# A change to a kernel

A Trainium2 kernel in Tile for eight cores. Each change is traced through the code before it is run; then its result is given, and at the end why.

## The inputs

From the reference program:

~~~python
D_MODEL = 1024
BATCH = 1
SEQ = 1024
DEPTH = 1
N_BRANCH = 4
MIX = D_MODEL // 4
ML_HEADS = 4
ML_DH = MIX // ML_HEADS
ML_CHUNK = 64
GLA_HEADS = 4
GLA_DH = MIX // GLA_HEADS
GLA_RANK = 16
GLA_TAU = 16.0
GLA_CHUNK = 16
CONF_WIDTH = 31
SC_WIDTH = 3
FFN_WIDTH = 3
FFN_HIDDEN = ((8 * D_MODEL // 3 + 255) // 256) * 256
EPS = 1e-6
IN_SPLITS = (
    ("ml_q", MIX), ("ml_k", MIX), ("ml_v", MIX), ("ml_o", MIX),
    ("ml_i", ML_HEADS), ("ml_f", ML_HEADS),
    ("gla_q", MIX), ("gla_k", MIX), ("gla_v", MIX), ("gla_r", MIX), ("gla_a", GLA_RANK),
    ("conf", 2 * MIX),
    ("sc", 3 * MIX),
    ("gate", N_BRANCH * D_MODEL),
)
IN_WIDTH = sum(w for _, w in IN_SPLITS)
kernel_name = "hybrid_gated_mlstm_gla_conformer_shortconv_block"
_drawn_inputs = setup_float32
def setup_float32(seed: int = 0) -> dict:
    key = jax.random.key(0)
    keys = list(jax.random.split(key, 40))
    def nrm(shape, scale):
        return jax.random.normal(keys.pop(), shape, jnp.float32) * scale
    L = DEPTH
    D = D_MODEL
    return {
        "x": nrm((BATCH, SEQ, D), 1.0),
        "c": nrm((BATCH, D), 1.0),
        "ada_w": nrm((L, D, 6 * D), 0.5 * D ** -0.5),
        "ada_b": nrm((L, 6 * D), 0.02),
        "tm_pre_g": 1.0 + nrm((L, D), 0.05),
        "tm_post_g": 1.0 + nrm((L, D), 0.05),
        "cm_pre_g": 1.0 + nrm((L, D), 0.05),
        "cm_post_g": 1.0 + nrm((L, D), 0.05),
        "w_in": nrm((L, D, IN_WIDTH), D ** -0.5),
        "ml_i_bias": nrm((L, ML_HEADS), 0.1),
        "ml_f_bias": 3.0 + nrm((L, ML_HEADS), 0.5),
        "ml_norm_g": 1.0 + nrm((L, MIX), 0.05),
        "w_ml_out": nrm((L, MIX, D), MIX ** -0.5),
        "gla_w_a2": nrm((L, GLA_RANK, MIX), GLA_RANK ** -0.5),
        "gla_a_bias": nrm((L, MIX), 0.1),
        "gla_norm_g": 1.0 + nrm((L, MIX), 0.05),
        "w_gla_out": nrm((L, MIX, D), MIX ** -0.5),
        "conf_dw_w": nrm((L, CONF_WIDTH, MIX), CONF_WIDTH ** -0.5),
        "conf_dw_b": nrm((L, MIX), 0.02),
        "conf_ln_g": 1.0 + nrm((L, MIX), 0.05),
        "conf_ln_b": nrm((L, MIX), 0.02),
        "w_conf_out": nrm((L, MIX, D), MIX ** -0.5),
        "conf_out_b": nrm((L, D), 0.02),
        "sc_dw_w": nrm((L, SC_WIDTH, MIX), SC_WIDTH ** -0.5),
        "w_sc_out": nrm((L, MIX, D), MIX ** -0.5),
        "merge_gate_b": nrm((L, N_BRANCH * D), 0.02),
        "w_o": nrm((L, D, D), D ** -0.5),
        "ffn_w_up": nrm((L, D, 2 * FFN_HIDDEN), D ** -0.5),
        "ffn_dw_w": nrm((L, FFN_WIDTH, 2 * FFN_HIDDEN), FFN_WIDTH ** -0.5),
        "ffn_w_down": nrm((L, FFN_HIDDEN, D), FFN_HIDDEN ** -0.5),
    }
def setup_float32(seed=0):
    import zlib
    import numpy as np
    out = dict(_drawn_inputs(seed))
    spreads = {}
    factors = {'tm_post_g': 3.828,
     'cm_pre_g': 2.903,
     'cm_post_g': 3.894,
     'ml_i_bias': 64.0,
     'ml_norm_g': 8.0,
     'gla_a_bias': 8.0,
     'gla_norm_g': 8.0,
     'conf_dw_b': 8.0,
     'conf_ln_g': 8.0,
     'conf_ln_b': 40.845,
     'conf_out_b': 29.215,
     'merge_gate_b': 8.0}
    for name, (base, spread) in spreads.items():
        noise = np.random.default_rng([zlib.crc32(name.encode()), seed]).standard_normal(out[name].shape)
        drawn = base * np.exp(spread * noise) if base else spread * noise
        out[name] = __import__('jax').numpy.asarray(drawn.astype(out[name].dtype))
    for name, factor in factors.items():
        out[name] = (out[name] * factor).astype(out[name].dtype)
    return out
def setup_inputs():
    return {k: jnp.asarray(v).astype(jnp.bfloat16) for k, v in setup_float32(0).items()}
~~~

## The kernel

This version passes the check below. Parts that the changes do not touch are left out, as marked.

~~~python
import numpy as np
import ml_dtypes
import concourse.bass as bass
import concourse.tile as tile
from concourse import mybir
from concourse import replica_groups as rgm
from concourse.libnrt import PhysicalAddress
BF = mybir.dt.bfloat16
F = mybir.dt.float32
I16 = mybir.dt.int16
A = mybir.ActivationFunctionType
O = mybir.AluOpType
X = mybir.AxisListType.X
ds = bass.ds
G8 = [list(range(8))]
EPS = 1e-6
NEG = -1e30
HW = 352
def input_shard_spec():
    return {
        "x": (None, ("core_a", "core_b", "hbm"), None),
        "c": (None, ("core_a", "core_b", "hbm")),
        "ada_w": (None, ("core_a", "core_b", "hbm"), None),
    }
# ... lines 25 to 45 left out
def kernel(tc, ins, outs):
    nc = tc.nc
    V, S, P, T = nc.vector, nc.scalar, nc.gpsimd, nc.tensor
# ... lines 49 to 54 left out
    with tc.sbuf_pool(name="sb", bufs=1) as sb, tc.psum_pool(name="ps", bufs=1) as ps:
        def psum(shape, dt, tag, bufs, name):
            return ps.tile(shape, dt, tag=tag, bufs=bufs, name=name)
        def mm(shape, name, dt=F):
            return psum(shape, dt, "mm", 4, name)
        def sm(shape, name, dt=F):
            return psum(shape, dt, "sm", 4, name)
        def t_(shape, dt, name, **k):
            return sb.tile(shape, dt, name=name, **k)
        live = []
        cap_now = [3.3]
        def ld(out, in_, cost=0.0, q=None, cap=None):
            cap = cap or cap_now[0]
            d = (q or nc.sync).dma_start(out=out, in_=in_)
            if cost:
                tot = 0.0
                for prev, c_ in reversed(live):
                    tot += c_
                    if tot >= cap:
                        tc.add_manual_dep(d.ins, prev.ins.name,
                                          mybir.DependencyInfo(mybir.DependencyClass.Sync, mybir.DependencyReason.DATA),
                                          reason="bounded DMA backlog")
                        break
                live.append((d, cost))
            return d
        def v128(name):
            return ins[name][0, :].rearrange("(r c) -> r c", c=128)
# ... lines 82 to 88 left out
        wg = [t_([128, 8, 128], BF, f"wg{b}") for b in range(4)]
        x_own = t_([128, 1024], BF, "x_own")
# ... lines 91 to 110 left out
        cob = t_([128, 1024], BF, "cob")
        ada_r = t_([128, 4096], BF, "ada_r", tag="w_up_s")
        ident, ones, negm = cb[:, 0, :], cb[:, 1, :], cb[:, 2, :]
        ndexp, ones4, d4 = cf[:, 0:512], cf[:, 512:640], cf[:, 640:644]
        oneh, ngm, nj0 = co[:, 0:8], co[:, 8:16], co[:, 16:24]
        def load_w1(j, cap=None):
            for k in (0, 4):
                ld(w1[j][:, k:k + 4], w_in[:, k:k + 4, ds(offs[j], 128)], 0.75, cap=cap)
        def load_wg(b):
            for k in (0, 4):
                ld(wg[b][:, k:k + 4], w_in[:, k:k + 4, ds(pid * 128 + 3352 + 1024 * b, 128)], 0.75)
        def row(r0, n, src, q=None):
            ld(R3[r0:r0 + n, :], src, q=q)
        ld(R1[0:6, :], ins["sc_dw_w"][0, :, :].rearrange("k (r c) -> (k r) c", c=128))
# ... lines 125 to 137 left out
        for r0, nm in ((34, "gla_norm_g"), (40, "conf_ln_g"), (42, "conf_ln_b")):
            row(r0, 2, v128(nm), q=P)
        on1 = t_([128, 128], F, "on1")
        epsh = t_([128, 8], F, "epsh")
# ... lines 142 to 156 left out
        keep = tc.keep_in_program_order
        keep(S.preload_act_table_set("natural_log_exp_and_others"))
        def a2a(dst, src, pat="R p S f -> S p R f"):
            with tc.collective(replica_groups=G8, shared_outs=[dst], sems=1) as cc:
                inc = cc.remote_dma_broadcast_einops(dst, src, remote_sem=cc.sems[0], rearrange=pat)
                cc.wait_inc(cc.sems[0], inc, acquire=[dst])
        def ag(dst, src):
            with tc.collective(replica_groups=G8, shared_outs=[dst], sems=1) as cc:
                inc = cc.remote_dma_broadcast_einops(dst, src, remote_sem=cc.sems[0], repeat="R p f -> S p R f")
                cc.wait_inc(cc.sems[0], inc, acquire=[dst])
        ET = mybir.EngineType
        with tc.manual_schedule(engines={ET.PE, ET.Activation, ET.DVE, ET.Pool}):
# ... lines 169 to 192 left out
            def mod_mm(w, n, name):
                pm = sm([128, 32], "pm" + name)
                for i in range(n):
                    T.matmul(pm[:, i:i + 1], w[:, 128 * i:128 * i + 128], cs[:], start=True, stop=True)
                mine = t_([128, n], F, "mm" + name)
                V.tensor_copy(mine[:], pm[:, 0:n])
                ev = t_([128, 8, n], F, "me" + name)
                res = t_([128, n], F, "mr" + name)
                def fin(bias):
                    V.tensor_reduce(out=res[:], in_=ev[:].rearrange("p r i -> p i r"), axis=X, op=O.add)
                    V.tensor_tensor(out=res[:], in0=res[:], in1=bias, op=O.add)
                return res, ev, mine, fin
            px = [mm([128, 4, 128], "px", BF) for _ in range(2)]
            def px_tr(i):
                for k in range(4):
                    T.transpose(px[i][:, k, :], xs[:, 512 * i + 128 * k:512 * i + 128 * k + 128], ident)
# ... lines 209 to 212 left out
            def to_cols(R, n, name):
                v = t_([128, n], F, name)
                pv = sm([128, n], "pv", BF)
                T.transpose(pv[:], R[0:n, :], ident[0:n, 0:n])
                V.tensor_copy(v[:], pv[:])
                return v
# ... lines 219 to 225 left out
            with tc.collective(replica_groups=G8, shared_outs=[ev_t[:]] + dsts, sems=5) as cc:
                incs = [cc.remote_dma_broadcast_einops(ev_t[:], mine_t[:], remote_sem=cc.sems[4], repeat="R p f -> S p R f")]
                for c in range(4):
# ... lines 229 to 234 left out
                    incs.append(cc.remote_dma_broadcast_einops(dsts[c], src, remote_sem=cc.sems[c], repeat="R p f -> S p R f"))
                cc.wait_inc(cc.sems[4], incs[0], acquire=[ev_t[:]])
                for c in range(4):
                    cc.wait_inc(cc.sems[c], incs[c + 1], acquire=[dsts[c]])
            row(38, 2, v128("conf_dw_b"))
            row(32, 2, v128("ml_norm_g"))
# ... lines 241 to 278 left out
            def diag(eng, i0):
                eng.tensor_tensor(out=dg[:, i0:i0 + 4, :], in0=ident.unsqueeze(1).to_broadcast([128, 4, 128]),
                                  in1=cw[:, i0:i0 + 4].unsqueeze(2).to_broadcast([128, 4, 128]), op=O.mult)
            for i0 in range(0, 28, 4):
                diag(P, i0)
            def modulate(k):
                o = hT[:, k // 2, :, k % 2, :]
                V.tensor_scalar(out=o, in0=o, scalar1=G1[:, k:k + 1], scalar2=SH1[:, k:k + 1], op0=O.mult, op1=O.add)
# ... lines 287 to 311 left out
            def load_dn(j, tag):
                r0, r1 = ((0, 128), (128, 256), (256, 352))[j]
                w = t_([128, 8, 1024], BF, f"w_dn{j}", tag=tag)
                for s4 in range(8):
                    ld(w[0:r1 - r0, s4], dn_d[r0:r1, s4, :], 0.8)
                w_dn.append(w)
            def proj(w, h, name, k0=0, k1=8, p_=None):
                p_ = p_ or mm([128, 512], name)
                for kt in range(k0, k1):
                    T.matmul(toks(p_), w[:, kt, :], hT[:, kt // 2, 4 * h:4 * h + 4, kt % 2, :], start=kt == 0, stop=kt == 7)
                return p_
            def toks(p_):
                return p_[:].rearrange("p (s t) -> p s t", s=4)
            gs = [t_([128, 8, 128], BF, f"gs{i}") for i in range(4)]
            gr = [t_([128, 8, 128], BF, f"gr{i}") for i in range(4)]
            def gate(b, h):
                return proj(wg[b], h, "p2")
            def gate_fin(b, h, p2):
                S.activation(gs[b][:, 4 * h:4 * h + 4, :], toks(p2), A.Tanh, scale=0.5, bias=hv[:, b:b + 1])
            def a2a_many(pairs):
                with tc.collective(replica_groups=G8, shared_outs=[d[:] for d, _, _ in pairs], sems=len(pairs)) as cc:
                    incs = []
                    for i, (d, s_, kind) in enumerate(pairs):
                        kw = {"rearrange": "R p S f -> S p R f"} if kind else {"repeat": "R p f -> S p R f"}
                        incs.append(cc.remote_dma_broadcast_einops(d[:], s_[:], remote_sem=cc.sems[i], **kw))
                    for i, (d, _, _) in enumerate(pairs):
                        cc.wait_inc(cc.sems[i], incs[i], acquire=[d[:]])
            prow = sm([128, 128], "prow")
            for kt in range(8):
# ... lines 341 to 349 left out
            pAB = [mm([128, 512], "p1") for _ in range(4)]
            def ab_step(k0, k1, js=(0, 1)):
                for kt in range(k0, k1):
                    if 0 in js and kt in (2, 3):
                        modulate(kt)
                    for i in [2 * j + h for j in js for h in range(2)]:
                        proj(w1[i // 2], i % 2, "p1", kt, kt + 1, pAB[i])
# ... lines 357 to 422 left out
            def decay(i):
                n = 32 * (i + 1)
                V.tensor_tensor(out=D3[:, :, o3[i]:o3[i] + n], in0=bg[:, :, n - 1:n].to_broadcast([128, 2, n]), in1=bg[:, :, 0:n], op=O.subtract)
# ... lines 426 to 432 left out
            PW = t_([128, 4, 128], BF, "PW")
# ... lines 434 to 470 left out
            pg_ = payb[:, 130:258].rearrange("p (a e) -> p a e", a=2)
            S.activation(sC[:, 4:8, 32:160], toks(p21), A.Copy)
            S.activation(sC[:, 5:8, 0:32], toks(p21)[:, 0:3, 96:128], A.Copy)
            p30 = proj(wg[3], 0, "p2", 0, 4)
            pSt = sm([128, 2, 130], "pSt")
            for a in range(2):
                T.matmul(pSt[:, a, :], ktm[:, 128 * a:128 * a + 128], vw[:, 2 * a:2 * a + 2, :], start=True, stop=True)
            V.tensor_copy(pm_[0:64], pSt[0:64, :, 0:65])
            V.tensor_copy(pm_[64:128], pSt[64:128, :, 65:130])
# ... lines 480 to 482 left out
            for a in range(2):
                T.transpose(pTg[:, 2 + a, :], kB[:, a, 192:320], ident)
            kdt = t_([128, 2, 128], BF, "kdt")
            V.tensor_copy(kdt[:], pTg[:, 2:4, :])
            V.tensor_copy(vtg[:], pTg[:, 0:2, :].rearrange("p a c -> p (a c)"))
            proj(wg[3], 0, "p2", 4, 8, p30)
            pSg = sm([128, 2, 128], "pSg")
            for a in range(2):
                T.matmul(pSg[:, a, :], kdt[:, a, :], vtg[:, 128 * a:128 * a + 128], start=True, stop=True)
            V.tensor_copy(pg_[0:64], pSg[0:64, :, 0:64])
            S.activation(pg_[64:128], pSg[64:128, :, 64:128], A.Copy)
            st = t_([128, 8, 140], F, "st", tag="la")
            a2a_many([(rC, sC, 1), (st, pay, 0)])
# ... lines 496 to 509 left out
            for g in range(2):
                for k in range(0, 8, 2):
                    ld(w_up[:, k:k + 2, g, :], up_d[:, k:k + 2, ds(pid * HW + 2816 * g, HW)], 0.55)
            gate_fin(3, 0, p30)
            gate_fin(3, 1, p31)
            V.tensor_scalar(out=qzg[0:64, :, 0, :], in0=rB[0:64, 0:2, :], scalar1=0.125, scalar2=None, op0=O.mult)
            V.tensor_scalar(out=qzg[64:128, :, 1, :], in0=rB[64:128, 0:2, :], scalar1=0.125, scalar2=None, op0=O.mult)
            a2a_many([(gr[3], gs[3], 1), (ev_r, mine_r, 0)])
            pQ = sm([128, 2, 2, 128], "pQ")
            for a in range(2):
                T.matmul(pQ[:, a], rA[:, 2 + a, :], qzm[:, a], start=True, stop=True)
            pS2 = sm([128, 8], "pS2")
            T.matmul(pS2[:, 0:4], bl, d4, start=True, stop=True)
            T.matmul(pS2[:, 4:8], ml_, d4, start=True, stop=True)
            colv = t_([128, 8], F, "colv")
# ... lines 525 to 571 left out
            GM = t_([128, 10, 8], F, "GM")
# ... lines 573 to 581 left out
            L = t_([128, 6, 8], F, "Lw")
# ... lines 583 to 603 left out
            def prods(eng, c0, n, w_, j0, j1):
                nj = j1 - j0
                eng.tensor_tensor(out=prod[:, j0:j1, c0:c0 + 2 * n].rearrange("p j (a e) -> p j a e", a=2),
                                  in0=stb[:, j0:j1, c0:c0 + 2 * n].rearrange("p j (a e) -> p j a e", a=2),
                                  in1=w_[:, :, j0:j1].rearrange("p a j -> p j a").unsqueeze(3).to_broadcast([128, nj, 2, n]), op=O.mult)
# ... lines 609 to 621 left out
            def conv(i):
                for k in range(31):
                    T.matmul(pc[:, i, :], dg[:, 6 + 2 * k + i, :], cu[:, i, 2 + k:130 + k], start=k == 0, stop=k == 30)
# ... lines 625 to 635 left out
            V.tensor_tensor(out=Gc[:], in0=mod_r[:, 24:32], in1=v1[:, 24:32], op=O.mult)
            us = t_([128, 2, 128], BF, "us")
            V.tensor_tensor(out=us[:], in0=psc[:], in1=scbg[:], op=O.mult)
            V.tensor_tensor(out=hx[:, 0], in0=nI[:], in1=ex3[:, 0].unsqueeze(2).to_broadcast([128, 4, 65]), op=O.mult)
            p21 = gate(2, 1)
            gate_fin(2, 1, p21)
            pC = sm([128, 258], "pC")
            for j in range(8):
                T.matmul(pC[:], ident, prod[:, j, :], start=j == 0, stop=j == 7)
            Cst = t_([128, 258], BF, "Cst")
            S.activation(Cst[:], pC[:], A.Copy)
            for i in range(2):
                S.activation(cd[:, i, :], pc[:, i, :], A.Identity, bias=v1[:, 38 + i:39 + i])
            load_dn(0, "bigD")
            mg = [t_([128, 8, 128], BF, f"mg{b}", tag=("mg0", "mg1", "gs2", "gs3")[b]) for b in range(4)]
            tsl = [slice(0, 64), slice(64, 128)]
            def branch(b, w, u):
                pys = []
                for hh in range(2):
                    py = mm([128, 4, 128], "py")
                    for k4 in range(4):
                        kt = 4 * hh + k4
                        for i in range(2):
                            T.matmul(py[:, k4, :], w[:, i, 128 * kt:128 * kt + 128], u[:, i, :], start=i == 0,
                                     stop=(i == 1 and b != 2))
                        if b == 2:
                            T.matmul(py[:, k4, :], cob[:, 128 * kt:128 * kt + 128], ones, start=False, stop=True)
                    pys.append(py)
                return pys
            def gated(b, pys, hh, t=slice(0, 128)):
                hs = slice(4 * hh, 4 * hh + 4)
                V.scalar_tensor_tensor(out=mg[b][:, hs, t], in0=gr[b][:, hs, t], scalar=1.0, in1=pys[hh][:, :, t], op0=O.add, op1=O.mult)
            p10 = gate(1, 0)
            pX = sm([128, 4, 65], "pX")
            for h in range(4):
                a, b = h // 2, h % 2
                T.matmul(pX[:, h, :], qzm[:, a, b, :], Cst[:, 65 * a:65 * a + 65], start=True, stop=True)
            pO = sm([128, 4, 64], "pO")
            for h in range(4):
# ... lines 675 to 680 left out
            H = t_([128, 8, 64], F, "H")
            hq = t_([128, 8, 64], F, "hq")
            den = t_([128, 2, 4], F, "den")
            hss = t_([128, 2, 8], F, "hss")
            hs2 = t_([128, 8], F, "hs2")
            Hn = t_([128, 8, 64], BF, "Hn")
            uT = t_([128, 4, 128], BF, "uT")
            S.activation(H[:, 4:8], pO[:], A.Copy)
            gate_fin(1, 0, p10)
            S.activation(hq[:, 4:8], pO[:], A.Square)
            bst = t_([128, 6], F, "bst")
            bag = t_([128, 4], F, "bag")
            V.tensor_tensor(out=hx[:, 1], in0=pX[:], in1=ex3[:, 1].unsqueeze(2).to_broadcast([128, 4, 65]), op=O.mult)
            V.bn_stats(bst[:], pct[:].rearrange("p a c -> p (a c)"))
            V.bn_aggr(bag[:, 0:2], bst[:])
            V.tensor_tensor(out=hx[:, 0], in0=hx[:, 0], in1=hx[:, 1], op=O.add)
            V.tensor_scalar(out=bag[:, 2:3], in0=bag[:, 1:2], scalar1=EPS, scalar2=None, op0=O.add)
            P.tensor_tensor(out=bag[:, 3:4], in0=bag[:, 2:3], in1=epsh[:, 0:1], op=O.pow)
            dn = hx[:, 0, :, 64:65].rearrange("p h o -> p (h o)")
            V.scalar_tensor_tensor(out=den[:, 0], in0=dn, scalar=-1.0, in1=dn, op0=O.mult, op1=O.max)
            V.tensor_tensor(out=den[:, 0], in0=den[:, 0], in1=ex3[:, 2], op=O.max)
            V.reciprocal(den[:, 1], den[:, 0])
            V.tensor_tensor(out=H[:, 0:4], in0=hx[:, 0, :, 0:64], in1=den[:, 1].unsqueeze(2).to_broadcast([128, 4, 64]), op=O.mult)
            S.activation(hq[:, 0:4], H[:, 0:4], A.Square)
            cn = t_([128, 256], BF, "cn")
            V.tensor_scalar(out=cn[:], in0=pct[:].rearrange("p a c -> p (a c)"), scalar1=bag[:, 0:1], scalar2=bag[:, 3:4],
                            op0=O.subtract, op1=O.mult)
            V.tensor_reduce(out=hss[:, 0, 4:8], in_=hq[:, 4:8], axis=X, op=O.add)
            V.tensor_scalar(out=hs2[:, 4:8], in0=hss[:, 0, 4:8], scalar1=1.0 / 64, scalar2=EPS, op0=O.mult, op1=O.add)
            V.tensor_reduce(out=hss[:, 0, 0:4], in_=hq[:, 0:4], axis=X, op=O.add)
            V.tensor_scalar(out=hs2[:, 0:4], in0=hss[:, 0, 0:4], scalar1=1.0 / 64, scalar2=EPS, op0=O.mult, op1=O.add)
            P.tensor_tensor(out=hss[:, 1], in0=hs2[:], in1=epsh[:], op=O.pow)
            V.tensor_tensor(out=Hn[:], in0=H[:], in1=hss[:, 1].unsqueeze(2).to_broadcast([128, 8, 64]), op=O.mult)
            V.tensor_tensor(out=og[:, 2:4], in0=og[:, 2:4], in1=rB[:, 6:8, :], op=O.mult)
            p11 = gate(1, 1)
            gate_fin(1, 1, p11)
            p00 = gate(0, 0)
            pcn = sm([128, 2, 128], "pcn", BF)
            for i in range(2):
                T.transpose(pcn[:, i, :], cn[:, 128 * i:128 * i + 128], ident)
            cv = t_([128, 2, 128], F, "cv")
            for i in range(2):
                S.activation(cv[:, i, :], pcn[:, i, :], A.Identity, scale=hv[:, 8 + i:9 + i], bias=hv[:, 10 + i:11 + i])
            ct2 = t_([128, 2, 128], F, "ct2")
            S.activation(ct2[:], cv[:], A.Tanh)
            gate_fin(0, 0, p00)
            uc = t_([128, 2, 128], BF, "uc")
            V.scalar_tensor_tensor(out=uc[:], in0=ct2[:], scalar=1.0, in1=cv[:], op0=O.add, op1=O.mult)
            p01 = gate(0, 1)
            gate_fin(0, 1, p01)
            with tc.collective(replica_groups=G8, shared_outs=[gr[b][:] for b in (2, 1, 0)], sems=3) as cc:
                incs = []
                for i, b in enumerate((2, 1, 0)):
                    incs.append(cc.remote_dma_broadcast_einops(gr[b][:], gs[b][:], remote_sem=cc.sems[i], rearrange="R p S f -> S p R f"))
                for i, b in enumerate((2, 1, 0)):
                    cc.wait_inc(cc.sems[i], incs[i], acquire=[gr[b][:]])
            pu = sm([128, 4, 128], "pu", BF)
            for i in range(4):
                T.transpose(pu[:, i, :], Hn[:, 2 * i:2 * i + 2, :].rearrange("p a b -> p (a b)"), ident)
            V.tensor_tensor(out=uT[:], in0=pu[:], in1=og[:], op=O.mult)
            keep(S.preload_act_table_set("natural_log_exp_and_others"))
            bc = [128, 8, 64]
            GB = [t_([128, 8, 64], BF, f"GB{i}", tag=("D1", "PW", "ATm")[i]) for i in range(3)]
            for i, g_ in enumerate((Gp[:], G2[:], SH2)):
                S.activation(GB[i][:], g_.unsqueeze(2).to_broadcast(bc), A.Copy)
            y3 = branch(3, w_sc, us)
            for hh in range(2):
                gated(3, y3, hh, tsl[0])
            def branch_t(b, w, u, t):
                py = mm([128, 8, 64], "py")
                for kt in range(8):
                    for i in range(2):
                        T.matmul(py[:, kt, :], w[:, i, 128 * kt:128 * kt + 128], u[:, i, t], start=i == 0, stop=(i == 1 and b != 2))
                    if b == 2:
                        T.matmul(py[:, kt, :], cob[:, 128 * kt:128 * kt + 128], ones[:, 0:64], start=False, stop=True)
                return py
            def gated_t(b, py, t):
                V.scalar_tensor_tensor(out=mg[b][:, :, t], in0=gr[b][:, :, t], scalar=1.0, in1=py[:], op0=O.add, op1=O.mult)
            def add_t(a, b, t):
                V.tensor_tensor(out=mg[a][:, :, t], in0=mg[a][:, :, t], in1=mg[b][:, :, t], op=O.add)
            def branches(t):
                return [branch_t(1, w_gla, uT[:, 2:4], t), branch_t(2, w_conf, uc, t), branch_t(0, w_ml, uT[:, 0:2], t)]
            def merge(ys, t, mid=None):
                gated_t(1, ys[0], t)
                add_t(1, 3, t)
                gated_t(2, ys[1], t)
                add_t(1, 2, t)
                if mid:
                    mid()
                gated_t(0, ys[2], t)
                add_t(0, 1, t)
            yA = branches(tsl[0])
            merge(yA, tsl[0], lambda: [gated(3, y3, hh, tsl[1]) for hh in range(2)])
            load_dn(1, "bigB0")
            def warm_on(rhs, n):
                pw = sm([128, 512], "warm")
                for i in range(n):
                    T.matmul(pw[:], ident, rhs, start=True, stop=True)
            warm_on(mg[1][:, :, 0:64], 3)
            mgd = mg[0]
            x1h = t_([128, 8, 128], BF, "x1h", tag="prod")
            h2a = [t_([128, 2, 8, 4, 64], BF, f"h2a{i}", tag=f"bigA{i}") for i in range(2)]
            h2 = [[t_([128, 4, 64], BF, f"h2{h}{c}", tag=("EqA", "EkA")[c]) for c in range(2)] for h in range(2)]
            ysq = t_([128, 2, 8, 64], BF, "ysq", tag="hq")
            wsq = t_([128, 2, 8, 64], BF, "wsq")
            wx = t_([128, 2, 8, 64], BF, "wx", tag="sA")
            wy = t_([128, 2, 8, 64], BF, "wy", tag="sB")
            wr = t_([128, 2, 8, 64], BF, "wr", tag="gr3")
            x1g = t_([128, 2, 8, 64], BF, "x1g", tag="sC")
            rst = t_([128, 4, 2, 64], F, "rst")
            qd = t_([128, 2, 64], F, "qd")
            def w_o_part(p3, h, d0):
                for i in range(p3.shape[1]):
                    for kt in range(8):
                        T.matmul(p3[:, i, :], w_o[:, kt, 128 * (d0 + i):128 * (d0 + i) + 128], mgd[:, kt, tsl[h]], start=kt == 0, stop=kt == 7)
            def colsum(sq):
                pq = sm([128, 64], "pq")
                for k in range(8):
                    T.matmul(pq[:], ones, sq[:, k, :], start=k == 0, stop=k == 7)
                return pq
            def rstd(src, i, scale, bias):
                S.activation(rst[:, i, 0, :], src, A.Ln, scale=scale, bias=cbias[:, 0:1])
                if bias is None:
                    S.activation(rst[:, i, 1, :], rst[:, i, 0, :], A.Exp, scale=-0.5)
                else:
                    S.activation(rst[:, i, 1, :], rst[:, i, 0, :], A.Exp, scale=-0.5, bias=bias)
                return rst[:, i, 1, :]
            def rows_(r_, n=8):
                return r_.unsqueeze(1).to_broadcast([128, n, 64])
            def post_sq(h, p3):
                n = p3[0].shape[1]
                sls = ((p3[0], slice(0, n)), (p3[1], slice(n, 8)))
                for p_, sl in sls:
                    S.activation(ysq[:, h, sl], p_[:], A.Square)
                    V.tensor_tensor(out=wy[:, h, sl], in0=p_[:], in1=GB[0][:, sl], op=O.mult)
                for p_, sl in sls:
                    S.activation(wsq[:, h, sl], wy[:, h, sl], A.Square)
                    V.tensor_tensor(out=wx[:, h, sl], in0=wy[:, h, sl], in1=xTo[:, sl, tsl[h]], op=O.mult)
            def post(h):
                py_ = colsum(ysq[:, h])
                r1 = rstd(py_[:], h, 0.25 / 1024, cbias[:, 1:2])
                yield
                pc_ = colsum(wx[:, h])
                pw_ = colsum(wsq[:, h])
                yield
                P.tensor_tensor(out=wr[:, h], in0=wy[:, h], in1=rows_(r1), op=O.mult)
                q = qd[:, h]
                V.tensor_tensor(out=q, in0=pw_[:], in1=r1, op=O.mult)
                V.scalar_tensor_tensor(out=q, in0=pc_[:], scalar=2.0, in1=q, op0=O.mult, op1=O.add)
                V.tensor_tensor(out=q, in0=q, in1=r1, op=O.mult)
                V.tensor_tensor(out=q, in0=q, in1=sxx[:, tsl[h]], op=O.add)
                V.tensor_scalar(out=q, in0=q, scalar1=0.0, scalar2=None, op0=O.max)
                r2 = rstd(q, 2 + h, 1.0 / 1024, None)
                V.tensor_tensor(out=x1h[:, :, tsl[h]], in0=wr[:, h], in1=xTo[:, :, tsl[h]], op=O.add)
                V.tensor_tensor(out=x1g[:, h], in0=x1h[:, :, tsl[h]], in1=GB[1][:], op=O.mult)
                for c in range(2):
                    ks = slice(4 * c, 4 * c + 4)
                    V.tensor_tensor(out=h2[h][c][:], in0=x1g[:, h, ks], in1=rows_(r2, 4), op=O.mult)
                    V.tensor_tensor(out=h2[h][c][:], in0=h2[h][c][:], in1=GB[2][:, ks], op=O.add)
                dst = [h2a[h][:, c].rearrange("p s k t -> p s (k t)") for c in range(2)]
                src = [h2[h][c][:].rearrange("p k t -> p (k t)") for c in range(2)]
                with tc.collective(replica_groups=G8, shared_outs=dst, sems=2) as cc:
                    incs = [cc.remote_dma_broadcast_einops(dst[c], src[c], remote_sem=cc.sems[c], repeat="R p f -> S p R f") for c in range(2)]
                    for c in range(2):
                        cc.wait_inc(cc.sems[c], incs[c], acquire=[dst[c]])
            x1t = [t_([66, 1024], BF, f"x1t{h}", tag=("hx", "x1t1")[h]) for h in range(2)]
            def x1_tr(h):
                n = 62 if h == 0 else 66
                px1_ = sm([128, 8, 128], "px1", BF)
                for o_, t in ((0, slice(2, 64)),) if h == 0 else ((0, slice(64, 128)), (64, slice(0, 2))):
                    for d in range(8):
                        T.transpose(px1_[o_:o_ + t.stop - t.start, d, :], x1h[:, d, t], ident)
                S.activation(x1t[h][0:n, :], px1_[0:n].rearrange("p a b -> p (a b)"), A.Copy)
# ... lines 854 to 857 left out
            post0 = post(0)
            next(post0)
            next(post0)
            yB = branches(tsl[1])
            for _ in post0:
                pass
            x1_tr(0)
            merge(yB, tsl[1])
            warm_on(x1g[:, 0], 12)
            def mid_b():
                p3b = [sm([128, 6, 64], "p3b"), sm([128, 2, 64], "p3b")]
                w_o_part(p3b[0], 1, 0)
                w_o_part(p3b[1], 1, 6)
                load_dn(2, "w_o_s")
                post_sq(1, p3b)
            def end_b():
                for _ in post(1):
                    pass
                keep(S.preload_act_table_set("silu_and_others"))
            v2 = to_cols(R2, 18, "v2")
            U = [[t_([128, 1160], BF, f"U{j}{g}", tag=(f"w1_{j}", f"wg{j}")[g]) for g in range(2)] for j in range(3)]
# ... lines 879 to 884 left out
            NT = (62, 66)
            def up(h, j, between=None, after=None):
                M = 128 if j < 2 else 96
# ... lines 888 to 915 left out
            def up_act(h, j, accs):
                M = 128 if j < 2 else 96
# ... lines 918 to 937 left out
            def gather0(dsts, srcs):
                with tc.collective(replica_groups=G8, shared_outs=dsts, sems=2, alternate_barrier_sems=True) as cc:
                    for arm in tc.SwitchCoreId([ET.Pool]):
# ... lines 941 to 946 left out
                        if me == 0:
# ... lines 948 to 951 left out
                            for i in range(2):
                                cc.wait_inc(cc.sems[i], inc, acquire=[dsts[i]])
            def down_mm(h, acts, p_, d0, n_d):
                for d in range(d0, d0 + n_d):
                    for j in range(3):
                        M = 128 if j < 2 else 96
                        for s in range(8):
                            T.matmul(p_[:, d - d0, 0:NT[h]], w_dn[j][0:M, s, 128 * d:128 * d + 128], acts[j][0:M, s, :],
                                     start=(j == 0 and s == 0), stop=(j == 2 and s == 7))
            rcol = t_([128, 2, 2], F, "rcol")
            def down_sq(h, p_, d0, n_d):
                n, sl = NT[h], slice(d0, d0 + n_d)
                S.activation(fsq[:, sl, 0:n], p_[:, :, 0:n], A.Square)
                V.tensor_tensor(out=ob[h][:, sl], in0=p_[:, :, 0:n], in1=Gc[:, sl].unsqueeze(2).to_broadcast([128, n_d, n]), op=O.mult)
            dps = {}
            def down_tr(h, d0, n_d):
                n = NT[h]
                if h not in dps:
                    dps[h] = ([sm([128, 4, 128], "po", BF) for _ in range(2)], sm([128, 8], "pqf"))
                po, pq = dps[h]
                for k in range(d0, d0 + n_d):
                    T.matmul(pq[0:n, 0:1], fsq[:, k, 0:n], ones[:, 0:1], start=k == 0, stop=k == 7)
                for d in range(d0, d0 + n_d):
                    T.transpose(po[d // 4][0:n, d % 4, :], ob[h][:, d, :], ident)
            def down_fin(h):
                n = NT[h]
                po, pq = dps[h]
                S.activation(rcol[0:n, h, 0:1], pq[0:n, 0:1], A.Ln, scale=1.0 / 1024, bias=cbias[0:n, 0:1])
                S.activation(rcol[0:n, h, 1:2], rcol[0:n, h, 0:1], A.Exp, scale=-0.5)
                hs = [po[c][0:n].rearrange("p a b -> p (a b)") for c in range(2)]
                V.scalar_tensor_tensor(out=ot[h][0][0:n], in0=hs[0], scalar=rcol[0:n, h, 1:2], in1=x1t[h][0:n, 0:512], op0=O.mult, op1=O.add)
                S.activation(ot[h][1][0:n], hs[1], A.Copy, scale=rcol[0:n, h, 1:2])
                V.tensor_tensor(out=ot[h][1][0:n], in0=ot[h][1][0:n], in1=x1t[h][0:n, 512:1024], op=O.add)
                gather0(list(land[h]), [ot[h][c][0:n] for c in range(2)])
                for c in range(2):
                    cs_ = slice(512 * c, 512 * c + 512)
                    fo = land[h][c]
                    if h == 0:
                        nc.sync.dma_start(out=out_r[2:64, :, cs_], in_=fo[0:62])
                    else:
                        nc.sync.dma_start(out=out_r[64:128, :, cs_], in_=fo[0:64])
                        nc.sync.dma_start(out=out_r[0:2, :, cs_], in_=fo[64:66])
# ... lines 994 to 1005 left out
            down_fin(0)
            down_mm(1, actB, pdb[0][:, 1:6], 1, 5)
            down_sq(1, pdb[0], 0, 6)
            down_mm(1, actB, pdb[1], 6, 2)
            down_tr(1, 0, 6)
            down_sq(1, pdb[1], 6, 2)
            down_tr(1, 6, 2)
            down_fin(1)
~~~

## The check

Each version is built for the chip and then run in the instruction-level simulator with its race detector on. The run must end, and the outputs must be finite and agree with the reference within bounds. A version can fail by a data race, a semaphore race, a deadlock, NaN or inf, wrong values, a read of memory that it has not written, or a refusal by the build. The simulator fills memory that was never written with NaN and refuses most reads of bytes that still belong to an earlier tile. Tile gives a tile its slot at its first write; tiles of one tag take their slots in the order in which the code first writes them, while other ready work may be reordered; a deadlock over slots is found when the kernel is built.

## Change 1, to the kernel above

~~~diff
--- before.py
+++ after.py
@@ -313,7 +313,7 @@
                 r0, r1 = ((0, 128), (128, 256), (256, 352))[j]
                 w = t_([128, 8, 1024], BF, f"w_dn{j}", tag=tag)
                 for s4 in range(8):
-                    ld(w[0:r1 - r0, s4], dn_d[r0:r1, s4, :], 0.8)
+                    ld(w[0:r1 - r0, s4], dn_d[r0:r1, s4, :], 0.8, cap=2.4 if j else None)
                 w_dn.append(w)
             def proj(w, h, name, k0=0, k1=8, p_=None):
                 p_ = p_ or mm([128, 512], name)
@@ -322,12 +322,24 @@
                 return p_
             def toks(p_):
                 return p_[:].rearrange("p (s t) -> p s t", s=4)
-            gs = [t_([128, 8, 128], BF, f"gs{i}") for i in range(4)]
-            gr = [t_([128, 8, 128], BF, f"gr{i}") for i in range(4)]
-            def gate(b, h):
-                return proj(wg[b], h, "p2")
+            gs = [t_([128, 2, 8, 64], BF, f"gs{i}") for i in range(4)]
+            gr = [t_([128, 2, 8, 64], BF, f"gr{i}") for i in range(4)]
+            tsl = [slice(0, 64), slice(64, 128)]
+            def gate(b, h, k0=0, k1=8, p_=None):
+                p_ = p_ or mm([128, 8, 64], "p2")
+                for kt in range(k0, k1):
+                    T.matmul(p_[:], wg[b][:, kt, :], hT[:, kt // 2, :, kt % 2, tsl[h]], start=kt == 0, stop=kt == 7)
+                return p_
             def gate_fin(b, h, p2):
-                S.activation(gs[b][:, 4 * h:4 * h + 4, :], toks(p2), A.Tanh, scale=0.5, bias=hv[:, b:b + 1])
+                S.activation(gs[b][:, h], p2[:], A.Tanh, scale=0.5, bias=hv[:, b:b + 1])
+            def gblock(bh, extra=None):
+                dst = [gr[b][:, h] for b, h in bh] + ([extra[0][:]] if extra else [])
+                with tc.collective(replica_groups=G8, shared_outs=dst, sems=len(dst)) as cc:
+                    incs = [cc.remote_dma_broadcast_einops(dst[i], gs[b][:, h], remote_sem=cc.sems[i], rearrange="R p S f -> S p R f") for i, (b, h) in enumerate(bh)]
+                    if extra:
+                        incs.append(cc.remote_dma_broadcast_einops(dst[-1], extra[1][:], remote_sem=cc.sems[len(bh)], repeat="R p f -> S p R f"))
+                    for i in range(len(dst)):
+                        cc.wait_inc(cc.sems[i], incs[i], acquire=[dst[i]])
             def a2a_many(pairs):
                 with tc.collective(replica_groups=G8, shared_outs=[d[:] for d, _, _ in pairs], sems=len(pairs)) as cc:
                     incs = []
@@ -471,7 +483,7 @@
             pg_ = payb[:, 130:258].rearrange("p (a e) -> p a e", a=2)
             S.activation(sC[:, 4:8, 32:160], toks(p21), A.Copy)
             S.activation(sC[:, 5:8, 0:32], toks(p21)[:, 0:3, 96:128], A.Copy)
-            p30 = proj(wg[3], 0, "p2", 0, 4)
+            p30 = gate(3, 0, 0, 4)
             pSt = sm([128, 2, 130], "pSt")
             for a in range(2):
                 T.matmul(pSt[:, a, :], ktm[:, 128 * a:128 * a + 128], vw[:, 2 * a:2 * a + 2, :], start=True, stop=True)
@@ -485,7 +497,7 @@
             kdt = t_([128, 2, 128], BF, "kdt")
             V.tensor_copy(kdt[:], pTg[:, 2:4, :])
             V.tensor_copy(vtg[:], pTg[:, 0:2, :].rearrange("p a c -> p (a c)"))
-            proj(wg[3], 0, "p2", 4, 8, p30)
+            gate(3, 0, 4, 8, p30)
             pSg = sm([128, 2, 128], "pSg")
             for a in range(2):
                 T.matmul(pSg[:, a, :], kdt[:, a, :], vtg[:, 128 * a:128 * a + 128], start=True, stop=True)
@@ -514,7 +526,7 @@
             gate_fin(3, 1, p31)
             V.tensor_scalar(out=qzg[0:64, :, 0, :], in0=rB[0:64, 0:2, :], scalar1=0.125, scalar2=None, op0=O.mult)
             V.tensor_scalar(out=qzg[64:128, :, 1, :], in0=rB[64:128, 0:2, :], scalar1=0.125, scalar2=None, op0=O.mult)
-            a2a_many([(gr[3], gs[3], 1), (ev_r, mine_r, 0)])
+            gblock([(3, 0), (3, 1)], (ev_r, mine_r))
             pQ = sm([128, 2, 2, 128], "pQ")
             for a in range(2):
                 T.matmul(pQ[:, a], rA[:, 2 + a, :], qzm[:, a], start=True, stop=True)
@@ -637,8 +649,6 @@
             us = t_([128, 2, 128], BF, "us")
             V.tensor_tensor(out=us[:], in0=psc[:], in1=scbg[:], op=O.mult)
             V.tensor_tensor(out=hx[:, 0], in0=nI[:], in1=ex3[:, 0].unsqueeze(2).to_broadcast([128, 4, 65]), op=O.mult)
-            p21 = gate(2, 1)
-            gate_fin(2, 1, p21)
             pC = sm([128, 258], "pC")
             for j in range(8):
                 T.matmul(pC[:], ident, prod[:, j, :], start=j == 0, stop=j == 7)
@@ -648,24 +658,6 @@
                 S.activation(cd[:, i, :], pc[:, i, :], A.Identity, bias=v1[:, 38 + i:39 + i])
             load_dn(0, "bigD")
             mg = [t_([128, 8, 128], BF, f"mg{b}", tag=("mg0", "mg1", "gs2", "gs3")[b]) for b in range(4)]
-            tsl = [slice(0, 64), slice(64, 128)]
-            def branch(b, w, u):
-                pys = []
-                for hh in range(2):
-                    py = mm([128, 4, 128], "py")
-                    for k4 in range(4):
-                        kt = 4 * hh + k4
-                        for i in range(2):
-                            T.matmul(py[:, k4, :], w[:, i, 128 * kt:128 * kt + 128], u[:, i, :], start=i == 0,
-                                     stop=(i == 1 and b != 2))
-                        if b == 2:
-                            T.matmul(py[:, k4, :], cob[:, 128 * kt:128 * kt + 128], ones, start=False, stop=True)
-                    pys.append(py)
-                return pys
-            def gated(b, pys, hh, t=slice(0, 128)):
-                hs = slice(4 * hh, 4 * hh + 4)
-                V.scalar_tensor_tensor(out=mg[b][:, hs, t], in0=gr[b][:, hs, t], scalar=1.0, in1=pys[hh][:, :, t], op0=O.add, op1=O.mult)
-            p10 = gate(1, 0)
             pX = sm([128, 4, 65], "pX")
             for h in range(4):
                 a, b = h // 2, h % 2
@@ -686,7 +678,6 @@
             Hn = t_([128, 8, 64], BF, "Hn")
             uT = t_([128, 4, 128], BF, "uT")
             S.activation(H[:, 4:8], pO[:], A.Copy)
-            gate_fin(1, 0, p10)
             S.activation(hq[:, 4:8], pO[:], A.Square)
             bst = t_([128, 6], F, "bst")
             bag = t_([128, 4], F, "bag")
@@ -696,6 +687,9 @@
             V.tensor_tensor(out=hx[:, 0], in0=hx[:, 0], in1=hx[:, 1], op=O.add)
             V.tensor_scalar(out=bag[:, 2:3], in0=bag[:, 1:2], scalar1=EPS, scalar2=None, op0=O.add)
             P.tensor_tensor(out=bag[:, 3:4], in0=bag[:, 2:3], in1=epsh[:, 0:1], op=O.pow)
+            V.tensor_reduce(out=hss[:, 0, 4:8], in_=hq[:, 4:8], axis=X, op=O.add)
+            V.tensor_scalar(out=hs2[:, 4:8], in0=hss[:, 0, 4:8], scalar1=1.0 / 64, scalar2=EPS, op0=O.mult, op1=O.add)
+            P.tensor_tensor(out=hss[:, 1, 4:8], in0=hs2[:, 4:8], in1=epsh[:, 4:8], op=O.pow)
             dn = hx[:, 0, :, 64:65].rearrange("p h o -> p (h o)")
             V.scalar_tensor_tensor(out=den[:, 0], in0=dn, scalar=-1.0, in1=dn, op0=O.mult, op1=O.max)
             V.tensor_tensor(out=den[:, 0], in0=den[:, 0], in1=ex3[:, 2], op=O.max)
@@ -705,15 +699,14 @@
             cn = t_([128, 256], BF, "cn")
             V.tensor_scalar(out=cn[:], in0=pct[:].rearrange("p a c -> p (a c)"), scalar1=bag[:, 0:1], scalar2=bag[:, 3:4],
                             op0=O.subtract, op1=O.mult)
-            V.tensor_reduce(out=hss[:, 0, 4:8], in_=hq[:, 4:8], axis=X, op=O.add)
-            V.tensor_scalar(out=hs2[:, 4:8], in0=hss[:, 0, 4:8], scalar1=1.0 / 64, scalar2=EPS, op0=O.mult, op1=O.add)
             V.tensor_reduce(out=hss[:, 0, 0:4], in_=hq[:, 0:4], axis=X, op=O.add)
             V.tensor_scalar(out=hs2[:, 0:4], in0=hss[:, 0, 0:4], scalar1=1.0 / 64, scalar2=EPS, op0=O.mult, op1=O.add)
-            P.tensor_tensor(out=hss[:, 1], in0=hs2[:], in1=epsh[:], op=O.pow)
-            V.tensor_tensor(out=Hn[:], in0=H[:], in1=hss[:, 1].unsqueeze(2).to_broadcast([128, 8, 64]), op=O.mult)
+            P.tensor_tensor(out=hss[:, 1, 0:4], in0=hs2[:, 0:4], in1=epsh[:, 0:4], op=O.pow)
             V.tensor_tensor(out=og[:, 2:4], in0=og[:, 2:4], in1=rB[:, 6:8, :], op=O.mult)
-            p11 = gate(1, 1)
-            gate_fin(1, 1, p11)
+            p21 = gate(2, 1)
+            gate_fin(2, 1, p21)
+            p10 = gate(1, 0)
+            gate_fin(1, 0, p10)
             p00 = gate(0, 0)
             pcn = sm([128, 2, 128], "pcn", BF)
             for i in range(2):
@@ -726,26 +719,7 @@
             gate_fin(0, 0, p00)
             uc = t_([128, 2, 128], BF, "uc")
             V.scalar_tensor_tensor(out=uc[:], in0=ct2[:], scalar=1.0, in1=cv[:], op0=O.add, op1=O.mult)
-            p01 = gate(0, 1)
-            gate_fin(0, 1, p01)
-            with tc.collective(replica_groups=G8, shared_outs=[gr[b][:] for b in (2, 1, 0)], sems=3) as cc:
-                incs = []
-                for i, b in enumerate((2, 1, 0)):
-                    incs.append(cc.remote_dma_broadcast_einops(gr[b][:], gs[b][:], remote_sem=cc.sems[i], rearrange="R p S f -> S p R f"))
-                for i, b in enumerate((2, 1, 0)):
-                    cc.wait_inc(cc.sems[i], incs[i], acquire=[gr[b][:]])
-            pu = sm([128, 4, 128], "pu", BF)
-            for i in range(4):
-                T.transpose(pu[:, i, :], Hn[:, 2 * i:2 * i + 2, :].rearrange("p a b -> p (a b)"), ident)
-            V.tensor_tensor(out=uT[:], in0=pu[:], in1=og[:], op=O.mult)
-            keep(S.preload_act_table_set("natural_log_exp_and_others"))
-            bc = [128, 8, 64]
-            GB = [t_([128, 8, 64], BF, f"GB{i}", tag=("D1", "PW", "ATm")[i]) for i in range(3)]
-            for i, g_ in enumerate((Gp[:], G2[:], SH2)):
-                S.activation(GB[i][:], g_.unsqueeze(2).to_broadcast(bc), A.Copy)
-            y3 = branch(3, w_sc, us)
-            for hh in range(2):
-                gated(3, y3, hh, tsl[0])
+            gblock([(2, 0), (2, 1), (1, 0), (1, 1), (0, 0)])
             def branch_t(b, w, u, t):
                 py = mm([128, 8, 64], "py")
                 for kt in range(8):
@@ -754,29 +728,43 @@
                     if b == 2:
                         T.matmul(py[:, kt, :], cob[:, 128 * kt:128 * kt + 128], ones[:, 0:64], start=False, stop=True)
                 return py
-            def gated_t(b, py, t):
-                V.scalar_tensor_tensor(out=mg[b][:, :, t], in0=gr[b][:, :, t], scalar=1.0, in1=py[:], op0=O.add, op1=O.mult)
-            def add_t(a, b, t):
-                V.tensor_tensor(out=mg[a][:, :, t], in0=mg[a][:, :, t], in1=mg[b][:, :, t], op=O.add)
+            def gated_t(b, py, h):
+                V.scalar_tensor_tensor(out=mg[b][:, :, tsl[h]], in0=gr[b][:, h], scalar=1.0, in1=py[:], op0=O.add, op1=O.mult)
+            def add_t(a, b, h):
+                V.tensor_tensor(out=mg[a][:, :, tsl[h]], in0=mg[a][:, :, tsl[h]], in1=mg[b][:, :, tsl[h]], op=O.add)
+            y3 = branch_t(3, w_sc, us, tsl[0])
+            gated_t(3, y3, 0)
+            for sl in (slice(4, 8), slice(0, 4)):
+                V.tensor_tensor(out=Hn[:, sl], in0=H[:, sl], in1=hss[:, 1, sl].unsqueeze(2).to_broadcast([128, 4, 64]), op=O.mult)
+            pu = sm([128, 4, 128], "pu", BF)
+            for c in (1, 0):
+                for i in (2 * c, 2 * c + 1):
+                    T.transpose(pu[:, i, :], Hn[:, 2 * i:2 * i + 2, :].rearrange("p a b -> p (a b)"), ident)
+                V.tensor_tensor(out=uT[:, 2 * c:2 * c + 2], in0=pu[:, 2 * c:2 * c + 2], in1=og[:, 2 * c:2 * c + 2], op=O.mult)
+            bc = [128, 8, 64]
+            GB = [t_([128, 8, 64], BF, f"GB{i}", tag=("D1", "PW", "ATm")[i]) for i in range(3)]
+            for i, g_ in enumerate((Gp[:], G2[:], SH2)):
+                S.activation(GB[i][:], g_.unsqueeze(2).to_broadcast(bc), A.Copy)
             def branches(t):
                 return [branch_t(1, w_gla, uT[:, 2:4], t), branch_t(2, w_conf, uc, t), branch_t(0, w_ml, uT[:, 0:2], t)]
-            def merge(ys, t, mid=None):
-                gated_t(1, ys[0], t)
-                add_t(1, 3, t)
-                gated_t(2, ys[1], t)
-                add_t(1, 2, t)
-                if mid:
-                    mid()
-                gated_t(0, ys[2], t)
-                add_t(0, 1, t)
+            def merge(ys, h):
+                gated_t(1, ys[0], h)
+                add_t(1, 3, h)
+                gated_t(2, ys[1], h)
+                add_t(1, 2, h)
+                gated_t(0, ys[2], h)
+                add_t(0, 1, h)
             yA = branches(tsl[0])
-            merge(yA, tsl[0], lambda: [gated(3, y3, hh, tsl[1]) for hh in range(2)])
+            merge(yA, 0)
+            p01 = gate(0, 1)
+            gate_fin(0, 1, p01)
+            gblock([(0, 1)])
+            keep(S.preload_act_table_set("natural_log_exp_and_others"))
             load_dn(1, "bigB0")
             def warm_on(rhs, n):
                 pw = sm([128, 512], "warm")
                 for i in range(n):
                     T.matmul(pw[:], ident, rhs, start=True, stop=True)
-            warm_on(mg[1][:, :, 0:64], 3)
             mgd = mg[0]
             x1h = t_([128, 8, 128], BF, "x1h", tag="prod")
             h2a = [t_([128, 2, 8, 4, 64], BF, f"h2a{i}", tag=f"bigA{i}") for i in range(2)]
@@ -858,11 +846,13 @@
             post0 = post(0)
             next(post0)
             next(post0)
+            y3 = branch_t(3, w_sc, us, tsl[1])
             yB = branches(tsl[1])
             for _ in post0:
                 pass
             x1_tr(0)
-            merge(yB, tsl[1])
+            gated_t(3, y3, 1)
+            merge(yB, 1)
             warm_on(x1g[:, 0], 12)
             def mid_b():
                 p3b = [sm([128, 6, 64], "p3b"), sm([128, 2, 64], "p3b")]
@@ -1006,8 +996,9 @@
             down_fin(0)
             down_mm(1, actB, pdb[0][:, 1:6], 1, 5)
             down_sq(1, pdb[0], 0, 6)
-            down_mm(1, actB, pdb[1], 6, 2)
+            down_mm(1, actB, pdb[1], 6, 1)
             down_tr(1, 0, 6)
+            down_mm(1, actB, pdb[1][:, 1:2], 7, 1)
             down_sq(1, pdb[1], 6, 2)
             down_tr(1, 6, 2)
             down_fin(1)
~~~

### Trace

1. Hunks in order.
   - `load_dn`: `cap=2.4 if j else None`, which affects manual DMA dependencies only.
   - `gs`/`gr`: `[128, 8, 128]` becomes `[128, 2, 8, 64]`. `tsl` moves up. `gate` now covers one token half into an `mm` bank. `gblock` is new and has one semaphore per half.
   - `p30` is built by `gate(3, 0, 0, 4)` and then `gate(3, 0, 4, 8, p30)`.
   - The gate 3 exchange becomes `gblock([(3, 0), (3, 1)], (ev_r, mine_r))`.
   - `gate(2, 1)` is removed before `pC`. `branch`, `gated`, `gate(1, 0)` and its `gate_fin` are also removed.
   - The `hss`/`hs2` columns 4:8 move up and the Pool power is split. `Hn` moves down.
   - `p11` is removed; `p21` and `p10` are placed there.
   - The three-gate collective becomes a five-half `gblock`. `gate(0, 1)` moves after merge A with its own `gblock([(0, 1)])`.
   - `y3` is computed per half. Its second half is multiplied after `post0` finishes.
   - The last `down_mm` is split in two.

2. `load_dn` with j=0 passes `None`, so `cap or cap_now[0]` gives the default; j=1 and 2 use 2.4. With cost 0.8, a load depends on the third earlier live entry if the costs are equal. Each such edge points backwards to a DMA traced earlier, so these edges alone form no cycle.

3. Shapes of `gate`. `proj` reads `hT[:, kt // 2, 4h:4h+4, kt % 2, :]` as four groups of 128 tokens. The new operand `hT[:, kt // 2, :, kt % 2, tsl[h]]` is eight groups of 64, so 512 columns. `mm([128, 8, 64])` in fp32 is 2048 bytes, one bank. For kt=0 `start` is true, kt=3 neither, kt=7 `stop`. The `p30` split runs 0..3 and 4..7 into the same tile, with `pSt` between in another tile, so the group stays whole. `gate_fin` writes `gs[b][:, h]`, eight by 64, matching `p2`.

4. `gblock` for gate 3: `dst` holds `gr[3][:, 0]`, `gr[3][:, 1]` and `ev_r[:]`, so three semaphores. The extra uses `cc.sems[len(bh)]` = `cc.sems[2]`, and the loop waits indices 0, 1, 2 with `incs[0..2]`. One increment source per semaphore, so no mixing.

5. Are the halves in the five-half `gblock` all written? It reads (2,0), (2,1), (1,0), (1,1), (0,0).
   - (2,1): `gate_fin(2, 1, p21)` stands above it.
   - (1,0): `gate_fin(1, 0, p10)` stands above it.
   - (0,0): `gate_fin(0, 0, p00)` stands above it.
   - (2,0) is not printed in either version, so its writer lies in unseen unchanged lines.
   - (1,1): the only printed writer was `gate_fin(1, 1, p11)`, and the diff removes it together with `p11 = gate(1, 1)`. No added line restores it; the additions at that place are `p21` and `p10`.

   The earlier code had its one writer on the removed line, so unchanged unseen lines would hold a second one only as a duplicate. `gs[1][:, 1]` is then sent unwritten: a fault met when the simulator runs the DMA.

6. The statistics. `hq[:, 4:8]` is written by `S.activation(hq[:, 4:8], pO[:], A.Square)`, before the moved reduce. `hs2[:, 4:8]` precedes the Pool power on columns 4:8, and 0:4 follow later with the second power. `Hn` in two slices reads `hss[:, 1, sl]`, written by the matching power. The Pool operands are all SBUF tiles, which matters since the Trainium skill says GpSimd cannot touch PSUM. All closed by those writers.

7. `pu` is transposed for i=2, 3, evacuated into `uT[:, 2:4]`, then i=0, 1. These are bf16 transposes of 128 columns, even and aligned. The DVE read of the first pair and the PE write of the second share a bank; Tile's same-bank tracking within a tensor serializes two engines. `og[:, 2:4]` is multiplied earlier, before its read here.

8. `mg` slots. `mg[3]` has tag `gs3`; its first write is `gated_t(3, y3, 0)`. The last reader of `gs[3]` is the gate 3 `gblock`, long before. `mg[2]` has tag `gs2`; its first write is in merge A, after the five-half `gblock`, the last reader of `gs[2]`. Both orders are forwards.

9. The `mm` pool has four slots. `y3` for half 0 takes one, and `yA` three; `p01` needs the first, freed by `gated_t(3, y3, 0)` ahead of it. For half 1, `y3` and `yB` are four tiles, whose readers come after `post0`. Inside `post` the column sums use `sm`, so the held `mm` tiles do not stop them. What the lines just before `post0` use is left out and not guessed at.

10. Which slots does the delayed `gated_t(3, y3, 1)` keep alive? It reads `gr[3][:, 1]`. Tile `gr[3]` is named `gr3`, and `wr = t_([128, 2, 8, 64], BF, "wr", tag="gr3")` takes the same tag. The pool is `bufs=1` and neither tile passes `bufs`, so there is one slot. That `mg` is given tags `gs2`/`gs3` and `wr` this one shows that a tile without a tag goes by its name.

11. Where is `wr` first written? In `post`, after the second `yield`: `P.tensor_tensor(out=wr[:, h], in0=wy[:, h], in1=rows_(r1), op=O.mult)`. Two `next(post0)` calls stop at the second yield. Then come `y3` and `yB` on PE, then `for _ in post0: pass`, which emits this write for h=0. Only afterwards come `x1_tr(0)` and `gated_t(3, y3, 1)`. Before the change, the half-1 read of `gr[3]` was inside `merge(yA, ...)` as `mid`, ahead of `post0`; that placement let the slot go.

12. Can the scheduler turn the order round? `tc.manual_schedule(engines={ET.PE, ET.Activation, ET.DVE, ET.Pool})` keeps the written order on DVE and Pool. On DVE the emission in the rest of `post0` includes `V.tensor_tensor(out=x1h[:, :, tsl[h]], in0=wr[:, h], ...)`, and `gated_t(3, y3, 1)` is written after it.

13. The cycle by hand. The Pool write of `wr` needs the `gr3` slot. The release of `gr[3]` depends on all its accessors, the DVE `gated_t(3, y3, 1)` included. That instruction stands behind the DVE `x1h` addition in DVE order. The `x1h` addition reads `wr`, so it waits for the Pool write. Pool → DVE `gated_t` → DVE `x1h` → Pool closes. No unseen line is part of it, and no timing opens it.

14. Rest, briefly. The split `down_mm(1, actB, pdb[1], 6, 1)` writes d-d0=0, and `pdb[1][:, 1:2]` with d0=7 also indexes 0 of the slice, so columns 6 and 7 land as before. Between them `down_tr` writes its own `po`/`pq` tiles. `gblock([(0, 1)])` follows `gate_fin(0, 1, p01)`, and its reader is the half-1 merge. The `preload_act_table_set` still precedes the first `rstd`.

15. Ranking. Two faults stand: the unwritten `gs[1][:, 1]`, which only a run can meet, and the `gr3` slot cycle, which holds on every schedule and is met during the build, since slot deadlocks are found there. The forecast is that the build stops with a deadlock over the slot shared by `gr[3]` and `wr`, before the missing half can be read.

Verdict before the run: it deadlocks (chance of passing: 2 in 100).

### Result

The version deadlocked.

~~~text
concourse.bass_interp.DeadlockException: Deadlock detected!
Tile w_dn2_1473 (needed by I-1474, InstDMACopy from kernel.py::68) is waiting for a slot of tag 'w_o_s' of pool 'sb' (bufs=1); all of that tag's slots are held by w_o_s_343.
Tile wr_1132 (needed by I-1317, InstTensorTensor from kernel.py::814) is waiting for a slot of tag 'gr3' of pool 'sb' (bufs=1); all of that tag's slots are held by gr3_365.
If the tiles on a line above must be live at the same time, raise bufs= for their tag or give some of them another tag.
Core 0, ins I-1325, InstTensorTensor from kernel.py::822 deadlocked waiting for instruction I-1317, InstTensorTensor from kernel.py::814 to complete in instruction I-1325
Core 0, ins I-1326, InstTensorTensor from kernel.py::823 deadlocked waiting for instruction I-1325, InstTensorTensor from kernel.py::822 to complete in instruction I-1326
Core 0, ins I-1327, InstTensorTensor from kernel.py::826 deadlocked waiting for instruction I-1326, InstTensorTensor from kernel.py::823 to complete in instruction I-1327
Core 0, ins I-1328, InstTensorTensor from kernel.py::827 deadlocked waiting for instruction I-1327, InstTensorTensor from kernel.py::826 to complete in instruction I-1328
Core 0, ins I-1329, InstTensorTensor from kernel.py::826 deadlocked waiting for instruction I-1326, InstTensorTensor from kernel.py::823 to complete in instruction I-1329
Core 0, ins I-1329, InstTensorTensor from kernel.py::826 deadlocked waiting for instruction I-1328, InstTensorTensor from kernel.py::827 to start in instruction I-1329
Core 0, ins I-1330, InstTensorTensor from kernel.py::827 deadlocked waiting for instruction I-1329, InstTensorTensor from kernel.py::826 to complete in instruction I-1330
Core 0, ins I-1331, InstRemoteDMABroadcastHostgenTriggerAnt from kernel.py::830 deadlocked waiting for instruction I-1317, InstTensorTensor from kernel.py::814 to start in instruction I-1331
[cut]
~~~

## Trying a fix

Step 13 names this cycle: wr_1132, needed by the Pool write I-1317 (line 814), waits for slot 'gr3' held by gr3_365, and the `x1h` addition I-1325 (line 822) waits for I-1317. `gated_t(3, y3, 1)` must precede it. Step 5's removed `p11` writer returns too.

~~~diff
--- before.py
+++ after.py
@@ -708,4 +708,6 @@
             p10 = gate(1, 0)
             gate_fin(1, 0, p10)
+            p11 = gate(1, 1)
+            gate_fin(1, 1, p11)
             p00 = gate(0, 0)
             pcn = sm([128, 2, 128], "pcn", BF)
@@ -848,9 +850,9 @@
             next(post0)
             y3 = branch_t(3, w_sc, us, tsl[1])
+            gated_t(3, y3, 1)
             yB = branches(tsl[1])
             for _ in post0:
                 pass
             x1_tr(0)
-            gated_t(3, y3, 1)
             merge(yB, 1)
             warm_on(x1g[:, 0], 12)
~~~

The last read of `gr[3]` now stands before the rest of `post0` on DVE and needs only `y3`, so its release no longer waits for `wr`. All five halves of the `gblock` have writers. `p21`, `p10`, `p11` and `p00` fit the four `mm` slots and are drained in order. No SBUF tile is added. What remains is risk in left-out lines and in the extra collective, neither of which the deadlocked build could exercise. Chance of passing: 82 in 100.

The patched version passed the check.

The pass confirms that the two hunks together suffice; it does not show that the `p11` hunk was needed, and the patched version was not run on a chip. The patch cures the deadlock, giving up part of the deferral: the half-1 product still stands after the first two parts of `post0`, but no longer after the rest of it. "must precede it" holds only while `wr` shares the slot; another free tag would do. "needs only `y3`" omits `gr[3][:, 1]`. That all five halves have writers guesses at left-out lines for (2,0).

## Why change 1 failed

The deciding rule, from the check's text on slots and the message: a slot goes to the next tile at its first write, after the holder's last access. Where the tag has one slot (`bufs=1`), a last access written behind a reader of the next tile, on an engine kept in written order, can then never come.

In the earlier kernel the shared tag was safe because `merge(yA, ...)` ran the half-1 product through `mid`, before `post0`. The `w_o_s` line is likely a consequence, because `w_o_part` for half 1 needs the merge behind the same point.

On a chip. The build stops while the instructions are being ordered, so no program exists and nothing reaches a chip.

The trace in hindsight. The forecast was right, and by the real cause. Steps 10 to 13 decided it, and they hold.

Step 4 says "One increment source per semaphore"; each is raised by eight senders adding 2, so 16 in all, though all of them run the same broadcast call. Its conclusion that no counts are mixed holds.

Step 5's second fault, `gs[1][:, 1]` unwritten, was never run, because the build stopped first; it rests on no left-out line writing that half. The patched version has `p11 = gate(1, 1)` and `gate_fin(1, 1, p11)` back, so its pass does not show what their absence would have done. Step 9 left the lines before `post0` open; the pass shows no deadlock there, but not what they hold.

To carry over. When a change moves the last read of a tile later, look for a later tile that carries its tag, and check that nothing which the moved read waits for, through data or through the written order of an engine, itself waits for that tile's first write. When gate halves are regrouped, check that each half sent still has its writer.
